# Rebalancing the FFN norm across engines: gained tiles and the rstd copy move to ScalarE, and the final square sum is seeded without a memset

A Trainium2 kernel in raw Bass, reviewed for correctness before it was run.

## The reference

~~~python
import jax, jax.numpy as jnp
from jax import lax
import numpy as np
D_MODEL = 1024
BATCH = 1
SEQ = 512
DEPTH = 1
DEC_BATCH = 1
DEC_SEQ = 64
PAST_LEN = 256
CHUNK = 64
Q_BLOCK = 128
N_MEM = 256
FOX_HEADS = 8
FOX_HEAD_DIM = 64
FOX_WIDTH = FOX_HEADS * FOX_HEAD_DIM
MLA_HEADS = 8
MLA_NOPE_DIM = 64
MLA_ROPE_DIM = 32
MLA_V_DIM = 64
MLA_WIDTH = MLA_HEADS * MLA_V_DIM
MLA_Q_RANK = 384
MLA_KV_RANK = 256
MIX_WIDTH = FOX_WIDTH + MLA_WIDTH
MEM_HEADS = 4
MEM_HEAD_DIM = 128
MEM_WIDTH = MEM_HEADS * MEM_HEAD_DIM
D_FF = -(-8 * D_MODEL // (3 * 256)) * 256
ROPE_THETA = 10000.0
RMS_EPS = 1e-6
FORGET_BIAS_INIT = 3.0
FOX_SCALE = FOX_HEAD_DIM ** -0.5
MLA_SCALE = (MLA_NOPE_DIM + MLA_ROPE_DIM) ** -0.5
MEM_SCALE = MEM_HEAD_DIM ** -0.5
IN_SPLITS = (FOX_WIDTH, FOX_WIDTH, FOX_WIDTH, FOX_HEADS, MLA_Q_RANK, MLA_KV_RANK, MLA_ROPE_DIM)
IN_WIDTH = 3 * FOX_WIDTH + FOX_HEADS + MLA_Q_RANK + MLA_KV_RANK + MLA_ROPE_DIM
kernel_name = "hybrid_fox_mla_streaming_step"
def rms_norm(x, g):
    xf = x.astype(jnp.float32)
    y = xf * lax.rsqrt(jnp.mean(xf * xf, axis=-1, keepdims=True) + RMS_EPS)
    return (y * g.astype(jnp.float32)).astype(x.dtype)
def rope_tables(pos):
    half = MLA_ROPE_DIM // 2
    inv = ROPE_THETA ** (-jnp.arange(half, dtype=jnp.float32) / half)
    ang = pos.astype(jnp.float32)[:, None] * inv[None, :]
    return jnp.cos(ang), jnp.sin(ang)
def apply_rope(x, cos, sin):
    xf = x.astype(jnp.float32)
    x1, x2 = jnp.split(xf, 2, axis=-1)
    return jnp.concatenate([x1 * cos - x2 * sin, x2 * cos + x1 * sin], axis=-1).astype(x.dtype)
def attend(q, k, v, q_pos, k_pos, scale, unit, q_bias=None, k_bias=None):
    s = jnp.einsum("bqhd,bkhd->bhqk", q, k).astype(jnp.float32) * scale
    if q_bias is not None:
        s = s + jnp.swapaxes(q_bias, 1, 2)[..., :, None] - jnp.swapaxes(k_bias, 1, 2)[..., None, :]
    visible = (k_pos[None, :] // unit) <= (q_pos[:, None] // unit)
    s = jnp.where(visible, s, -jnp.inf)
    p = jax.nn.softmax(s, axis=-1).astype(v.dtype)
    return jnp.einsum("bhqk,bkhd->bqhd", p, v)
def attend_blocks(q, k, v, q_pos, k_pos, scale, unit, q_bias=None, k_bias=None):
    B, T, H, dk = q.shape
    nb = T // Q_BLOCK
    qb = jnp.swapaxes(q.reshape(B, nb, Q_BLOCK, H, dk), 0, 1)
    pb = q_pos.reshape(nb, Q_BLOCK)
    if q_bias is None:
        out = lax.map(lambda a: attend(a[0], k, v, a[1], k_pos, scale, unit), (qb, pb))
    else:
        bb = jnp.swapaxes(q_bias.reshape(B, nb, Q_BLOCK, H), 0, 1)
        out = lax.map(lambda a: attend(a[0], k, v, a[1], k_pos, scale, unit, a[2], k_bias), (qb, pb, bb))
    return jnp.swapaxes(out, 0, 1).reshape(B, T, H, v.shape[-1])
def project_mixers(h, pos, w_in, b_f, g_cq, w_uq, g_ckv):
    B, T, _ = h.shape
    z = h @ w_in
    offs = np.cumsum(IN_SPLITS)[:-1].tolist()
    q_f, k_f, v_f, f_logit, c_q, c_kv, k_r = jnp.split(z, offs, axis=-1)
    fox_q = q_f.reshape(B, T, FOX_HEADS, FOX_HEAD_DIM)
    fox_k = k_f.reshape(B, T, FOX_HEADS, FOX_HEAD_DIM)
    fox_v = v_f.reshape(B, T, FOX_HEADS, FOX_HEAD_DIM)
    logf = jax.nn.log_sigmoid((f_logit + b_f).astype(jnp.float32))
    cos, sin = rope_tables(pos)
    q_m = (rms_norm(c_q, g_cq) @ w_uq).reshape(B, T, MLA_HEADS, MLA_NOPE_DIM + MLA_ROPE_DIM)
    q_nope, q_rope = jnp.split(q_m, [MLA_NOPE_DIM], axis=-1)
    mla_q = jnp.concatenate([q_nope, apply_rope(q_rope, cos[:, None, :], sin[:, None, :])], axis=-1)
    ckv = rms_norm(c_kv, g_ckv)
    kr = apply_rope(k_r, cos, sin)
    return fox_q, fox_k, fox_v, logf, mla_q, ckv, kr
def mla_keys_values(ckv, kr, w_ukv):
    B, S, _ = ckv.shape
    kv = (ckv @ w_ukv).reshape(B, S, MLA_HEADS, MLA_NOPE_DIM + MLA_V_DIM)
    k_nope, v = jnp.split(kv, [MLA_NOPE_DIM], axis=-1)
    k = jnp.concatenate([k_nope, jnp.broadcast_to(kr[:, :, None, :], (B, S, MLA_HEADS, MLA_ROPE_DIM))], axis=-1)
    return k, v
def memory_kv(mem, g_mem_src, w_mk, w_mv):
    B, M, _ = mem.shape
    m = rms_norm(mem, g_mem_src)
    return ((m @ w_mk).reshape(B, M, MEM_HEADS, MEM_HEAD_DIM),
            (m @ w_mv).reshape(B, M, MEM_HEADS, MEM_HEAD_DIM))
def trunk_layer(x, pos, mem_k, mem_v, past, w):
    (g_mix, w_in, b_f, g_cq, w_uq, g_ckv, w_ukv, g_fox_out, g_mla_out, w_o,
     g_mem, w_mq, w_mo, g_ffn, w_gate, w_up, w_down) = w
    B, T, _ = x.shape
    h = rms_norm(x, g_mix)
    fox_q, fox_k, fox_v, logf, mla_q, ckv, kr = project_mixers(h, pos, w_in, b_f, g_cq, w_uq, g_ckv)
    if past is None:
        cum = jnp.cumsum(logf, axis=1)
        fox_o = attend_blocks(fox_q, fox_k, fox_v, pos, pos, FOX_SCALE, 1, cum, cum)
        mk, mv = mla_keys_values(ckv, kr, w_ukv)
        mla_o = attend_blocks(mla_q, mk, mv, pos, pos, MLA_SCALE, CHUNK)
    else:
        c_fk, c_fv, c_lf, c_ckv, c_kr = past
        P = c_fk.shape[1]
        k_pos = jnp.arange(P + T, dtype=jnp.int32)
        cum = jnp.cumsum(jnp.concatenate([c_lf.astype(jnp.float32), logf], axis=1), axis=1)
        fox_o = attend(fox_q, jnp.concatenate([c_fk, fox_k], axis=1), jnp.concatenate([c_fv, fox_v], axis=1),
                       pos, k_pos, FOX_SCALE, 1, cum[:, P:], cum)
        mk, mv = mla_keys_values(jnp.concatenate([c_ckv, ckv], axis=1), jnp.concatenate([c_kr, kr], axis=1), w_ukv)
        mla_o = attend(mla_q, mk, mv, pos, k_pos, MLA_SCALE, CHUNK)
    mixed = jnp.concatenate([rms_norm(fox_o.reshape(B, T, FOX_WIDTH), g_fox_out),
                             rms_norm(mla_o.reshape(B, T, MLA_WIDTH), g_mla_out)], axis=-1)
    x = x + mixed @ w_o
    q = (rms_norm(x, g_mem) @ w_mq).reshape(B, T, MEM_HEADS, MEM_HEAD_DIM)
    s = jnp.einsum("bqhd,bmhd->bhqm", q, mem_k).astype(jnp.float32) * MEM_SCALE
    p = jax.nn.softmax(s, axis=-1).astype(mem_v.dtype)
    o = jnp.einsum("bhqm,bmhd->bqhd", p, mem_v).reshape(B, T, MEM_WIDTH)
    x = x + o @ w_mo
    hf = rms_norm(x, g_ffn)
    x = x + (jax.nn.silu(hf @ w_gate) * (hf @ w_up)) @ w_down
    return x, (fox_k, fox_v, logf, ckv, kr)
def setup_inputs(seed: int = 0) -> dict:
    key = jax.random.key(seed)
    ks = iter(jax.random.split(key, 40))
    f32 = jnp.float32
    def nrm(shape, scale=1.0):
        return jax.random.normal(next(ks), shape, f32) * scale
    def gain(n):
        return 1.0 + nrm((DEPTH, n), 0.02)
    L = DEPTH
    return {
        "x_prompt": nrm((BATCH, SEQ, D_MODEL)),
        "x_sample": nrm((DEC_BATCH, DEC_SEQ, D_MODEL)),
        "mem_prompt": nrm((BATCH, N_MEM, D_MODEL)),
        "cache_fox_k": nrm((L, DEC_BATCH, PAST_LEN, FOX_HEADS, FOX_HEAD_DIM)),
        "cache_fox_v": nrm((L, DEC_BATCH, PAST_LEN, FOX_HEADS, FOX_HEAD_DIM)),
        "cache_fox_logf": jax.nn.log_sigmoid(FORGET_BIAS_INIT + nrm((L, DEC_BATCH, PAST_LEN, FOX_HEADS))),
        "cache_mla_ckv": nrm((L, DEC_BATCH, PAST_LEN, MLA_KV_RANK)),
        "cache_mla_kr": nrm((L, DEC_BATCH, PAST_LEN, MLA_ROPE_DIM)),
        "cache_mem_k": nrm((L, DEC_BATCH, N_MEM, MEM_HEADS, MEM_HEAD_DIM)),
        "cache_mem_v": nrm((L, DEC_BATCH, N_MEM, MEM_HEADS, MEM_HEAD_DIM)),
        "g_mix": gain(D_MODEL),
        "w_in": nrm((L, D_MODEL, IN_WIDTH), D_MODEL ** -0.5),
        "b_f": FORGET_BIAS_INIT + nrm((L, FOX_HEADS), 0.1),
        "g_cq": gain(MLA_Q_RANK),
        "w_uq": nrm((L, MLA_Q_RANK, MLA_HEADS * (MLA_NOPE_DIM + MLA_ROPE_DIM)), MLA_Q_RANK ** -0.5),
        "g_ckv": gain(MLA_KV_RANK),
        "w_ukv": nrm((L, MLA_KV_RANK, MLA_HEADS * (MLA_NOPE_DIM + MLA_V_DIM)), MLA_KV_RANK ** -0.5),
        "g_fox_out": gain(FOX_WIDTH),
        "g_mla_out": gain(MLA_WIDTH),
        "w_o": nrm((L, MIX_WIDTH, D_MODEL), MIX_WIDTH ** -0.5),
        "g_mem_src": gain(D_MODEL),
        "w_mk": nrm((L, D_MODEL, MEM_WIDTH), D_MODEL ** -0.5),
        "w_mv": nrm((L, D_MODEL, MEM_WIDTH), D_MODEL ** -0.5),
        "g_mem": gain(D_MODEL),
        "w_mq": nrm((L, D_MODEL, MEM_WIDTH), D_MODEL ** -0.5),
        "w_mo": nrm((L, MEM_WIDTH, D_MODEL), MEM_WIDTH ** -0.5),
        "g_ffn": gain(D_MODEL),
        "w_gate": nrm((L, D_MODEL, D_FF), D_MODEL ** -0.5),
        "w_up": nrm((L, D_MODEL, D_FF), D_MODEL ** -0.5),
        "w_down": nrm((L, D_FF, D_MODEL), D_FF ** -0.5),
        "g_final": 1.0 + nrm((D_MODEL,), 0.02),
    }
def reference(x_prompt, x_sample, mem_prompt, cache_fox_k, cache_fox_v, cache_fox_logf,
              cache_mla_ckv, cache_mla_kr, cache_mem_k, cache_mem_v,
              g_mix, w_in, b_f, g_cq, w_uq, g_ckv, w_ukv, g_fox_out, g_mla_out, w_o,
              g_mem_src, w_mk, w_mv, g_mem, w_mq, w_mo, g_ffn, w_gate, w_up, w_down, g_final):
    t_p = x_prompt.shape[1]
    t_s = x_sample.shape[1]
    past_len = cache_fox_k.shape[2]
    pos_p = jnp.arange(t_p, dtype=jnp.int32)
    pos_s = past_len + jnp.arange(t_s, dtype=jnp.int32)
    xp, xs = x_prompt, x_sample
    rows_p, rows_s, mem_p = [], [], []
    for l in range(DEPTH):
        w = (g_mix[l], w_in[l], b_f[l], g_cq[l], w_uq[l], g_ckv[l], w_ukv[l], g_fox_out[l], g_mla_out[l], w_o[l],
             g_mem[l], w_mq[l], w_mo[l], g_ffn[l], w_gate[l], w_up[l], w_down[l])
        mk_p, mv_p = memory_kv(mem_prompt, g_mem_src[l], w_mk[l], w_mv[l])
        xp, rp = trunk_layer(xp, pos_p, mk_p, mv_p, None, w)
        past = (cache_fox_k[l], cache_fox_v[l], cache_fox_logf[l], cache_mla_ckv[l], cache_mla_kr[l])
        xs, rs = trunk_layer(xs, pos_s, cache_mem_k[l], cache_mem_v[l], past, w)
        rows_p.append(rp)
        rows_s.append(rs)
        mem_p.append((mk_p, mv_p))
    y_prompt = rms_norm(xp, g_final)
    y_sample = rms_norm(xs, g_final)
    p_fox_k = jnp.stack([r[0] for r in rows_p])
    p_fox_v = jnp.stack([r[1] for r in rows_p])
    p_fox_logf = jnp.stack([r[2] for r in rows_p])
    p_mla_ckv = jnp.stack([r[3] for r in rows_p])
    p_mla_kr = jnp.stack([r[4] for r in rows_p])
    p_mem_k = jnp.stack([m[0] for m in mem_p])
    p_mem_v = jnp.stack([m[1] for m in mem_p])
    s_fox_k = jnp.stack([r[0] for r in rows_s])
    s_fox_v = jnp.stack([r[1] for r in rows_s])
    s_fox_logf = jnp.stack([r[2] for r in rows_s])
    s_mla_ckv = jnp.stack([r[3] for r in rows_s])
    s_mla_kr = jnp.stack([r[4] for r in rows_s])
    return (y_prompt, y_sample, p_fox_k, p_fox_v, p_fox_logf, p_mla_ckv, p_mla_kr, p_mem_k, p_mem_v,
            s_fox_k, s_fox_v, s_fox_logf, s_mla_ckv, s_mla_kr)
_drawn_inputs = setup_inputs
def setup_inputs(seed=0):
    import zlib
    import numpy as np
    out = dict(_drawn_inputs(seed))
    spreads = {}
    factors = {'g_cq': 5.288,
     'g_ckv': 3.034,
     'g_fox_out': 5.478,
     'g_mla_out': 5.395,
     'g_mem_src': 2.948,
     'g_mem': 8.0,
     'g_ffn': 5.029,
     'g_final': 7.551,
     'cache_mla_ckv': 8.0,
     'cache_mla_kr': 4.365}
    for name, (base, spread) in spreads.items():
        noise = np.random.default_rng([zlib.crc32(name.encode()), seed]).standard_normal(out[name].shape)
        drawn = base * np.exp(spread * noise) if base else spread * noise
        out[name] = __import__('jax').numpy.asarray(drawn.astype(out[name].dtype))
    for name, factor in factors.items():
        out[name] = (out[name] * factor).astype(out[name].dtype)
    return out
~~~

## The kernel before

This version passed the check below.

Parts that the change does not touch are left out, as marked.

~~~python
from contextlib import ExitStack
import numpy as np
import concourse.bass as bass
from concourse import mybir
F32 = mybir.dt.float32
F32R = mybir.dt.float32r
BF16 = mybir.dt.bfloat16
ALU = mybir.AluOpType
ACT = mybir.ActivationFunctionType
AX = mybir.AxisListType.X
D = 1024
TP, TS = 512, 64
T = TP + TS
HT = T // 2
PAST = 256
NK = TP + PAST + TS
HK = NK // 2
H, HD = 8, 64
QR, KVR, RD = 384, 256, 32
NM, MH, MD = 256, 4, 128
FF = 2816
KT = D // 128
FT = FF // 128
TT = 5
WB = 1024
FOX_SCALE = HD ** -0.5
MLA_SCALE = (HD + RD) ** -0.5
MEM_SCALE = MD ** -0.5
EPS = 1e-6
BIG = 3.0e38
MASKED = -1.0e30
B_G, B_CQ2, B_CKV, B_V, B_QK = 0, 4, 5, 7, 11
B_UQ = (19, 21, 22, 24)
B_KV = (20, 23)
B_WOF, B_MK, B_WOM, B_MV, B_MQ = (25, 26, 28, 30), (27, 29, 31, 33), (32, 34, 36, 38), (35, 37, 39, 41), (40, 42, 43, 44)
B_MO = 45
B_FRONT = 49
BLOCK_COLS = [768 if b < 4 or b in B_UQ else 1024 for b in range(B_FRONT)]
BLOCK_AT = [sum(BLOCK_COLS[:b]) for b in range(B_FRONT + 1)]
DOWN_K = (8, 8, 6)
TICKS = 80
LAST = 96
QK_AT = (1, 3, 5, 7, 10, 12, 15, 17, 20, 22)
UQ_AT = (25, 34, 38, 48, 50, 56, 64, 70)
KP_AT = (30, 40, 54, 60)
V_AT = ((27, 32, 33, 42, 43, 44, 45), (52, 53, 58, 62, 63, 66, 67))
RB_AT = (23, 28, 36, 46, 68, 74, 80, 86)
FC_AT = 59
FR_AT = 72
WO_AT = (76, 78, 82, 84, 88, 90, 92, 94)
CHUNKS = sorted([t + k for t in UQ_AT + KP_AT + RB_AT + WO_AT + (FR_AT,) for k in (0, 1)]
# ... lines 52 to 55 left out
FILLER_END = {14: QK_AT[1], 15: QK_AT[3], 16: QK_AT[5], 17: QK_AT[7], 18: QK_AT[9], 19: UQ_AT[1] + 1, 20: V_AT[0][6], 21: UQ_AT[3] + 1, 22: UQ_AT[5] + 1, 23: V_AT[1][6],
              24: UQ_AT[7] + 1, 25: WO_AT[1] + 1, 26: WO_AT[3] + 1, 28: WO_AT[5] + 1, 30: WO_AT[7] + 1}
G_MIX, G_CQ, G_CKV, G_OUT, G_MEM, G_FFN, G_FIN, G_SRC, G_BF = 0, 8, 11, 13, 21, 29, 37, 45, 53
C_GAIN, C_ID, C_TABQ, C_TABK, C_MASK = 0, 64, 192, 192 + T, 192 + 2 * T
C_END = C_MASK + 256
S_EPS, S_RCM, S_RC2, S_T10, S_F10, S_NMAX, S_SUM, S_RI, S_COL, S_RCC, S_MCOL, S_MRC = (
    0, 1, 6, 11, 21, 31, 36, (56, 80), 66, 71, 76, 78)
S_LSD, S_LRC = S_SUM, S_SUM + 10
def tok(tt):
    return 128 if tt < 4 else TS
def build(nc, i_, o_, cum_dram):
# ... lines 67 to 187 left out
    with ExitStack() as ctx:
        ps = ctx.enter_context(nc.psum_tensor("ps", [128, 8, 512], F32))
        flat = ps[:, :, :].rearrange("p a b -> p (a b)")
        def sem(name):
            return ctx.enter_context(nc.semaphore(name))
# ... lines 193 to 265 left out
        PAIR_QK = (3, 0, 1, 2, 3, 0, 1, 2)
        PAIR_WOM = (3, 0, 1, 3, 0, 1, 3, 0)
        PAIR_MQ = (3, 0, 2, 2)
        PAIR_MO = (2, 1, 0, 3, 2, 1, 0, 3)
        P_AT = (0, 128, 384, 768, 1280)
# ... lines 271 to 283 left out
        T_OF = {0: 2, 1: 3, 2: 1, 3: 4}
        t_hi = [th[0][:, :, :], th[1][:, :, :], th[2][:, :, :], hhi[:, 0:4, x_high]]
        t_lo = [tl[0][:, :, :], tl[1][:, :, :], tl[2][:, :, :], hlo[:, 0:4, x_high]]
        W_X = [(t[:, 0:4, x_low], l[:, 0:4, x_low]) for t, l in ((hhi, hlo),)] + [(hhi[:, 4:8, x_low], hlo[:, 4:8, x_low])] \
            + [(t_hi[n], t_lo[n]) for n in range(4)] + [(hhi[:, 4:8, x_high], hlo[:, 4:8, x_high])]
        W_T = {2: 17, 3: 18, 4: 19, 5: 20}
        NW = FT - 2
        DOWN = [(m, c) for c in range(3) for m in range(2)] + [(m, c) for m in range(2, KT) for c in range(3)]
        DOWN_W = [128 * DOWN_K[c] for m, c in DOWN]
        V_S, V_G1, V_U2, V_U3, V_L2, V_L3, V_UH, V_U4, V_L4, V_U1, V_G2, V_GR, V_L6, V_HID = 1, 5, 6, 7, 8, 9, 10, 11, 12, 13, 14, 15, 16, 17
        V_OVER = {V_G1: 1, V_U2: 2, V_U3: 3, V_UH: 4, V_U4: 5, V_U1: 6, V_G2: 7, V_GR: 8, V_HID: 9}
        V_0, V_N = 8, 17
        V_LAST = V_0 + V_N * (NW - 1)
        W_FREE = {1: V_G2, 2: V_U2, 3: V_U3, 4: V_U4, 5: V_U1}
        W_SUM = {2: 1, 3: 3, 4: 0, 6: 2}
        W_LOW = {2: V_L2, 3: V_L3, 4: V_L4, 6: V_L6}
        W_POOL = {0: 1, 1: 2, 5: 3}
        W_BANK = (0, 1, 2, 3, 4, 5, 1)
# ... lines 302 to 362 left out
        def _(pe):
# ... lines 364 to 697 left out
            query(0, 0, 8, lambda k: pe.wait_ge(r_lo, k + 1))
            pe.wait_ge(r_acc, 7)
            columns(2, sqacc).then_inc(n_col, 1)
            memory_values(3)
            pe.wait_ge(n_rc, 4)
            spread(rows2(2), small[:, S_RCC:S_RCC + 5], range(TT)).then_inc(n_row, 1)
            pe.wait_ge(r_acc, 7)
            query(1, 0, 8)
            def mscores(s):
# ... lines 707 to 711 left out
                if s < 2:
                    pe.wait_ge(n_rs, 4)
                else:
                    pe.wait_ge(m_ex, s - 1)
# ... lines 716 to 774 left out
            QUERY_AT = {0: (2, 0, 1), 1: (2, 1, 2), 2: (2, 2, 3), 3: (2, 3, 4), 4: (2, 4, 5), 5: (2, 5, 6), 6: (2, 6, 8),
# ... lines 776 to 798 left out
            for c in range(4):
                pe.wait_ge(g_lo, c + 1)
                pe.wait_ge(r_x, 8 + (7, 6, 5, 8)[c])
                if c == 2:
                    pe.wait_ge(n_rs, 5)
                for k in range(KT):
                    if c == 0:
                        pe.wait_ge(r_lo, 8 + k + 1)
                    if c == 1 and k == 4:
                        pe.wait_ge(n_rc, 5)
                        for tt in range(TT):
                            bank, at = (4 + tt, HT) if tt < 4 else (7, HT + 128)
                            mm = spread(ps[:, bank, at:512], small[:, S_RCC:S_RCC + 5], range(tt, tt + 1))
                        mm.then_inc(n_row, 1)
                    for half in range(2):
                        cc = slice(half * HT, half * HT + HT)
# ... lines 815 to 817 left out
                if c == 0:
                    pe.wait_ge(r_acc, 7 + 7)
                    pe.wait_ge(r_x, 8 + 8)
                    columns(7, sqacc, at=HT + 192).then_inc(n_col, 1)
            def seven(p):
                for j in range(7):
# ... lines 824 to 854 left out
                        pe.wait_ge(s_hidlo, t + 1)
                    for half in range(2):
                        cc = slice(half * HT, half * HT + HT)
                        mm = product(ps[:, 4 * (m % 2) + 2 + half, 0:HT], [ffw(n, lo, DOWN_K[c], 128)[:, k, :] for lo in (0, 1)],
                                     [h_tile(t)[:, cc], hidlo[:, t, cc]], t == 0, t == FT - 1)
                if k1 == DOWN_K[c]:
                    mm.then_inc(g_used, 1)
            pe.wait_ge(w_vec, V_LAST + V_OVER[V_U3])
            for c in range(2):
                for k in range(0, DOWN_K[c], 2):
                    down_part(2 * c, k, k + 2)
                    down_part(2 * c + 1, k, k + 2)
            for n in range(4, 3 * KT - 3):
                m, c = DOWN[n]
                if m >= 2 and c == 0:
                    pe.wait_ge(r_x, 16 + m - 1)
                down_part(n, 0, DOWN_K[c])
            def last_columns(half):
                pe.wait_ge(r_acc, 14 + 8 + half)
                for n in range(3):
                    at = half * HT + 96 * n
                    mm = nc.tensor.matmul(ps[0:96, 4 + half, n:n + 1], sqacc[:, at:at + 96], ones[:, 0:1], start=True, stop=True)
                mm.then_inc(n_col, 1)
            def last_rows(half):
                pe.wait_ge(n_rc, 6 + half)
                for n in range(3):
                    at = S_LRC + 3 * half + n
                    mm = nc.tensor.transpose(ps[:, half, 96 * n:96 * n + 96], small[0:96, at:at + 1].to_broadcast([96, 128]),
                                             ident[0:96, 0:96])
                mm.then_inc(n_row, 1)
            pe.wait_ge(r_x, 16 + KT - 2)
            for half in range(2):
                cc = slice(half * HT, half * HT + HT)
                for c in range(3):
                    n, kn = 3 * (KT - 1) + c, DOWN_K[c]
                    if half == 0:
                        pe.wait_ge(g_lo, 4 + 3 * NW + n + 1)
# ... lines 892 to 906 left out
        def _(act):
# ... lines 908 to 922 left out
            for j in range(KT):
                act.wait_ge(s_x[j], 16)
                activation(hhi[:, j, :], xs[:, j, :], scale=gains[:, G_MIX + j:G_MIX + j + 1]).then_inc(s_hhi, 1)
                if j == 0:
                    act.wait_ge(f_load[0], 16)
# ... lines 928 to 930 left out
                if j == 1:
                    activation(sqacc[:, 0:T], xs[:, 0, :], ACT.Square).then_inc(s_sq, 1)
                elif j > 1:
                    need(act, s_acc, j - 3)
                    activation(tmp2[:, (j - 1) % 2, :], xs[:, j - 1, :], ACT.Square).then_inc(s_sq, 1)
            act.wait_ge(s_acc, 5)
            activation(tmp2[:, 1, :], xs[:, 7, :], ACT.Square).then_inc(s_sq, 1)
            split(3)
            split(4)
            act.wait_ge(s_gdone, 2)
            activation(halves(cqhi[:, 0, :]), two(0), scale=gains[:, G_CQ:G_CQ + 1]).then_inc(s_cqhi, 1)
            activation(halves(sq2[:, 0:T]), two(0), ACT.Square).then_inc(s_cqsq, 1)
            used(act, 3)
            activation(halves(cqhi[:, 1, :]), two(1), scale=gains[:, G_CQ + 1:G_CQ + 2]).then_inc(s_cqhi, 1)
            act.wait_ge(s_acc, 7)
            activation(halves(tmp2[:, 0, :]), two(1), ACT.Square).then_inc(s_cqsq, 1)
            split(5)
            act.wait_ge(n_col, 1)
            deviation(small[:, S_RCM:S_RCM + 5], ps[:, 0, 0:5], D).then_inc(n_sd, 1)
            used(act, B_CQ2)
            activation(halves(cqhi[:, 2, :]), two(3), scale=gains[:, G_CQ + 2:G_CQ + 3]).then_inc(s_cqhi, 1)
            activation(halves(tmp2[:, 1, :]), two(3), ACT.Square).then_inc(s_cqsq, 1)
            split(6)
            for j in range(2):
                used(act, B_CKV + j)
                activation(halves(ckvf[:, j, 0:T]), two((1, 3)[j])).then_inc(s_kvev, 1)
                if j == 0:
                    activation(halves(sqacc[:, 0:T]), two(1), ACT.Square).then_inc(s_kvsq, 1)
                    split(7)
                else:
                    act.wait_ge(s_cqacc, 1)
                    activation(halves(tmp2[:, 0, :]), two(3), ACT.Square).then_inc(s_kvsq, 1)
            split(8)
            split(9)
# ... lines 965 to 967 left out
            act.wait_ge(s_cv, 48)
            act.wait_ge(s_init, 2)
            for t in (5, 6):
                activation(va[:, :, t, :, :], vst[:, t, :].rearrange("p (g h e) -> p g h e", g=2, h=4)).then_inc(s_vhi, 1)
# ... lines 972 to 1027 left out
            def high(j):
                act.wait_ge(s_fev, nth(RB_AT[j] + 1) + 1)
                activation(hhi[:, j, :], out_of(j), scale=gains[:, G_OUT + j:G_OUT + j + 1]).then_inc(s_ohi, 1)
                if j == 0:
                    act.wait_ge(x_qlo, H)
                    act.wait_ge(x_qdup, H)
                    activation(sqacc[:, 0:T], out_of(j), ACT.Square).then_inc(s_osq, 1)
                elif j == 4:
                    act.wait_ge(s_fdone, nth(FC_AT) + 1)
                    activation(sqacc[:, 0:T], out_of(j), ACT.Square).then_inc(s_osq, 1)
                else:
                    if j == 1:
# ... lines 1040 to 1042 left out
                    need(act, s_oacc, j - 2 if j < 4 else j - 3)
                    activation(tmp2[:, j % 2, :], out_of(j), ACT.Square).then_inc(s_osq, 1)
            HIGH_AT = (26, 31, 41, 51, 71, 77, 83, 89)
            QUERY_HI_AT = {1: 2, 2: 3, 9: 4, 10: 5, 19: 6, 20: 7}
            KEY_HI_AT = {5: 2, 6: 3, 14: 4, 15: 5, 23: 6, 28: 7}
            SPLIT_AT = {2: 16, 4: 17, 8: 18, 13: 19, 18: 20, 23: 21, 36: 22, 46: 23, 52: 24, 59: 25, 68: 26, 73: 27, 82: 28, 86: 29,
                        87: 30, 92: 31, 93: 32}
            for s in range(LAST + 1):
# ... lines 1051 to 1090 left out
                if s in (70, 71):
                    k = 4 * (s - 70)
                    act.wait_ge(s_qk, 70)
                    activation(msq[:, k:k + 4, :].rearrange("p a b -> p (a b)"), memf[:, k:k + 4, :].rearrange("p a b -> p (a b)"),
                               ACT.Square).then_inc(s_mmact, 1)
                if 74 <= s < 82:
                    k = s - 74
                    activation(memh[:, k, :], memf[:, k, :], scale=gains[:, G_SRC + k:G_SRC + k + 1]).then_inc(s_mmact, 1)
            def memory_key_hi(m):
                act.wait_ge(s_mkev, m + 1)
# ... lines 1101 to 1106 left out
            for m in range(8):
                act.wait_ge(r_x, m + 1)
                if m == 0:
                    activation(sqacc[:, 0:T], xa[:, 0, :], ACT.Square).then_inc(r_sq, 1)
                else:
                    need(act, r_acc, m - 2)
                    activation(two(PAIR_WOM[m]), halves(xa[:, m, :]), ACT.Square).then_inc(r_sq, 1)
                if m < 4:
                    activation(hhi[:, m, :], xa[:, m, :], scale=gains[:, G_MEM + m:G_MEM + m + 1]).then_inc(r_hi, 1)
                if m == 1:
                    split(35)
# ... lines 1118 to 1127 left out
            for m in range(4, 8):
                activation(hhi[:, m, :], xa[:, m, :], scale=gains[:, G_MEM + m:G_MEM + m + 1]).then_inc(r_hi, 1)
            split(41)
            split(42)
# ... lines 1132 to 1137 left out
            for t in range(2):
                activation(vmf[:, t, :], ps[:, 4 + t, :], scale=small[:, S_MRC + t:S_MRC + t + 1]).then_inc(s_mvev, 1)
            split(44)
            act.wait_ge(s_mqev, 2)
# ... lines 1142 to 1170 left out
            for m in range(8):
                act.wait_ge(r_x, 8 + m + 1)
                if m == 0:
                    activation(sqacc[:, 0:T], xb[:, 0, :], ACT.Square).then_inc(r_sq, 1)
                else:
                    need(act, r_acc, 7 + m - 2)
                    activation(tmp2[:, m % 2, :], xb[:, m, :], ACT.Square).then_inc(r_sq, 1)
                activation(hhi[:, m, :], xb[:, m, :], scale=gains[:, G_FFN + m:G_FFN + m + 1]).then_inc(r_hi, 1)
                if m == 1:
                    split(48)
                elif m == 2:
                    act.wait_ge(s_out, 32)
                    part(0)
                elif m == 4:
                    used(act, 46)
                    part(1)
                elif m == 6:
                    used(act, 47)
                    part(2)
            used(act, 48)
            part(3)
            act.wait_ge(n_col, 5)
            deviation(small[:, S_COL:S_COL + 5], ps[:, 7, HT + 192:HT + 197], D).then_inc(n_sd, 1)
            def t_high(n):
                act.wait_ge(t_f, T_OF[n])
                activation(t_hi[n], tf[:, T_OF[n] - 1, :, :]).then_inc(r_hi, 1)
            def op_high(j, p):
                raw = w_raw(p)
                if p == (0, None):
                    act.wait_ge(g_used, (1, 1, 2, 2, 3, 3, 4)[j])
                else:
                    reach(act, g_used, 4 + j + 1, 7, back(p))
                if j in (0, 1, 5):
                    act.wait_ge(w_load[p[0] % 2], 32 * (p[0] // 2 + 1)) if p[1] is None else \
                        act.wait_ge(w_load[p[0] % 2], p[1] * 32 + 32 * (p[0] // 2 + 1))
                    src = raw[:, 1, 512:1024] if j == 5 else raw[:, 0, 512 * j:512 * j + 512]
                else:
                    n = W_SUM[j]
                    sums_done(act, n, p)
                    src = ss[:, n, :]
                    if j == 4:
                        src = first_sum(p)
# ... lines 1213 to 1226 left out
            def gate_silu(q):
                if q == (NW - 1, None):
                    act.wait_ge(w_vec, V_LAST + 8)
                else:
                    reach(act, w_vec, V_0 + V_GR, V_N, q)
                activation(tmp2[:, 0, :], tmp2[:, 0, :], ACT.Silu).then_inc(w_copy, 2 if q[1] is None else 1)
            def early_silu(t):
                act.wait_ge(s_gr, t + 1)
                activation(tmp2[:, 0, :], tmp2[:, 0, :], ACT.Silu).then_inc(s_silu, 1)
            first = (0, None)
            early_silu(0)
# ... lines 1238 to 1263 left out
            G_END = 4 + 7 * NW
# ... lines 1265 to 1284 left out
            down_part(2)
            gate_silu(last)
            for t in range(8, 12):
                hid_high(t)
            down_part(3)
            for t in range(12, 21):
                hid_high(t)
            act.wait_ge(w_vec, V_LAST + 9)
            hid_high(21)
            for m in range(KT):
                for c in range(3):
                    n = 3 * m + c + 4
                    if n < KT * len(DOWN_K):
                        down_part(n)
                if m == KT - 2:
                    activation(small[0:96, S_LSD:S_LSD + 1], small[0:96, S_EPS:S_EPS + 1], ACT.Sqrt)
                if m < KT - 1:
                    act.wait_ge(r_x, 16 + m + 1)
                    need(act, r_acc, 14 + m)
                    activation(tmp2[:, 0, :], xb[:, m, :], ACT.Square).then_inc(r_sq, 1)
            for half in range(2):
                cc = slice(half * HT, half * HT + HT)
                act.wait_ge(r_x, 16 + KT + half)
                act.wait_ge(r_acc, 14 + KT - 1)
                activation(tmp2[:, 0, cc], xb[:, KT - 1, cc], ACT.Square).then_inc(r_sq, 1)
                act.wait_ge(n_col, 6 + half)
                activation(small[0:96, S_LSD + 3 * half:S_LSD + 3 * half + 3], ps[0:96, 4 + half, 0:3], ACT.Sqrt,
                           bias=small[0:96, S_EPS:S_EPS + 1], scale=1.0 / D).then_inc(n_sd, 1)
        @block.vector
        def _(dve):
            v = nc.vector
            def gain(g, j):
                return gains[:, g + j:g + j + 1]
            v.memset(ones[:, :], 1.0)
            v.memset(small[:, 1:96], 1.0)
            v.memset(sqacc[:, T:TT * 128], 1.0)
            v.memset(sq2[:, T:TT * 128], 1.0)
            v.memset(probs[0:TS, P_AT[4] + 320:P_AT[4] + 384], 0.0)
            v.memset(small[:, S_EPS:S_EPS + 1], EPS).then_inc(s_init, 1)
            def add_square(j):
                dve.wait_ge(s_sq, j + 1)
                need(dve, s_acc, j - 1)
                v.tensor_tensor(sqacc[:, 0:T], sqacc[:, 0:T], tmp2[:, j % 2, :], ALU.add).then_inc(s_acc, 1)
            dve.wait_ge(z_hi, 1)
            v.tensor_tensor(wlo[:, 0, 0:384], wraw[:, 0, 0:384], f(whi[:, 0, 0:384]), ALU.subtract).then_inc(z_lo, 1)
# ... lines 1330 to 1338 left out
            dve.wait_ge(s_hlo, KT)
            v.memset(vst[64:128, 6, :], 0.0).then_inc(s_init, 1)
            def cq_low(j, pair):
                dve.wait_ge(s_cqhi, j + 1)
# ... lines 1343 to 1345 left out
            def cq_add(j):
                dve.wait_ge(s_cqsq, j + 1)
                need(dve, s_cqacc, j - 1)
                v.tensor_tensor(sq2[:, 0:T], sq2[:, 0:T], tmp2[:, j - 1, :], ALU.add).then_inc(s_cqacc, 1)
            cq_low(0, 0)
            cq_low(1, 1)
# ... lines 1352 to 1361 left out
            cq_add(2)
            dve.wait_ge(n_row, 1)
            v.tensor_copy(rstd[:, :], rows2(0)).then_inc(n_rs, 1)
            dve.wait_ge(n_rs, 1)
            ta, tb = vst[64:96, 0:2, 0:HT], vst[64:96, 2:4, 0:HT]
            za, zb = tabk[0:8, :], ncum[:, 0:T]
            v.tensor_tensor(halves(za), two(2)[0:8], halves(rstd[0:8, :]), ALU.mult).then_inc(s_f, 1)
            v.tensor_tensor(tabk[64:128, :], tabk[64:128, :], rstd[64:128, :], ALU.mult).then_inc(s_kr, 1)
            dve.wait_ge(s_f, 1)
            v.tensor_scalar(za, za, gains[0:8, G_BF:G_BF + 1], None, ALU.add).then_inc(s_kr, 1)
            dve.wait_ge(s_kr, 1)
            v.tensor_tensor(ta, two(2)[64:96], halves(tabk[64:96, :]), ALU.mult).then_inc(s_krt, 1)
# ... lines 1374 to 1381 left out
            dve.wait_ge(s_kvsq, 2)
            v.tensor_tensor(sqacc[:, 0:T], sqacc[:, 0:T], tmp2[:, 0, :], ALU.add).then_inc(s_kvacc, 1)
            dve.wait_ge(s_ccol, 1)
            dve.wait_ge(s_rc2, 1)
# ... lines 1386 to 1445 left out
            for i in range(3):
# ... lines 1447 to 1457 left out
                else:
                    v.tensor_tensor(halves(kt[:, 0:T]), two(pair), halves(rstd[:, :]), ALU.mult).then_inc(s_qkev, 1)
                    key_dup(0)
                    key_dup(1)
# ... lines 1462 to 1550 left out
            REST_AT = {5: 17, 9: 18, 14: 19, 19: 20, 24: 21, 37: 22, 47: 23, 53: 24, 60: 25, 69: 26, 75: 27, 83: 28, 87: 29, 88: 30, 93: 31, 94: 32}
            LOW_AT = (27, 32, 42, 52, 72, 78, 84, 90)
            QUERY_DUP_AT = {1: 2, 2: 3, 9: 4, 10: 5, 19: 6, 20: 7}
            MEMORY_LO_AT = (75, 76, 77, 80, 81, 82, 83, 84)
            KEY_DUP_AT = {5: 2, 6: 3, 14: 4, 15: 5, 23: 6, 26: 7}
            for s in range(LAST + 1):
# ... lines 1557 to 1588 left out
                if s == 91:
                    dve.wait_ge(n_row, 2)
                    v.tensor_copy(rmem[:, :], ps[:, 5, 0:NM]).then_inc(n_rs, 1)
                if s in (92, 93):
                    dve.wait_ge(n_rs, 2)
                    memory_key(s - 92)
                if s == 95:
# ... lines 1596 to 1603 left out
                if s in MEMORY_LO_AT:
                    k = MEMORY_LO_AT.index(s)
                    dve.wait_ge(s_mmact, 2 + k + 1)
                    v.scalar_tensor_tensor(meml[:, k, :], memf[:, k, :], gain(G_SRC, k), f(memh[:, k, :]),
                                           ALU.mult, ALU.subtract).then_inc(s_mmlo, 1)
            dve.wait_ge(n_row, 3)
            dve.wait_ge(s_xa1, 16)
            v.tensor_copy(rstd[:, :], rows2(4)).then_inc(n_rs, 1)
            memory_key(2)
            dve.wait_ge(n_rs, 3)
            def low2(m):
                dve.wait_ge(r_hi, m + 1)
                v.scalar_tensor_tensor(hlo[:, m, :], xa[:, m, :], gain(G_MEM, m), f(hhi[:, m, :]),
                                       ALU.mult, ALU.subtract).then_inc(r_lo, 1)
            def square_sum(m, at, count, source=None):
                dve.wait_ge(r_sq, at + m + 1)
                need(dve, r_acc, count + m - 1)
                v.tensor_tensor(halves(sqacc[:, 0:T]), halves(sqacc[:, 0:T]), source or halves(tmp2[:, m % 2, :]), ALU.add)\
                    .then_inc(r_acc, 1)
            for m in range(8):
                if m % 2:
# ... lines 1625 to 1627 left out
                if m > 0:
                    dve.wait_ge(r_x, m)
                v.tensor_tensor(two(PAIR_WOM[m]), two(PAIR_WOM[m]), halves(rstd[:, :]), ALU.mult).then_inc(s_wmt, 1)
                dve.wait_ge(s_wmt, m + 1)
                v.tensor_tensor(halves(xa[:, m, :]), halves(xa[:, m, :]), two(PAIR_WOM[m]), ALU.add).then_inc(r_x, 1)
# ... lines 1633 to 1641 left out
            def norm_rows(nth_, bank):
                dve.wait_ge(n_sd, nth_)
                v.reciprocal(small[:, S_RCC:S_RCC + 5], small[:, S_COL:S_COL + 5]).then_inc(n_rc, 1)
                dve.wait_ge(n_row, nth_)
                v.tensor_copy(rstd[:, :], rows2(bank)).then_inc(n_rs, 1)
                dve.wait_ge(n_rs, nth_)
            norm_rows(4, 2)
            def query(h):
# ... lines 1650 to 1693 left out
            for m in range(8):
                if m % 2:
                    used(dve, B_MO + m // 2)
                else:
                    dve.wait_ge(s_gdone, 7 + m // 2)
                v.tensor_tensor(halves(xb[:, m, :]), two(PAIR_MO[m]), halves(xa[:, m, :]), ALU.add).then_inc(r_x, 1)
                if m >= 1:
                    low3(m - 1)
# ... lines 1702 to 1705 left out
            def t_sum(n, a, b):
                dve.wait_ge(x_hf, KT)
                if n in (2, 4):
                    dve.wait_ge(t_f, n - 1 if n == 2 else 2)
# ... lines 1710 to 1714 left out
            def early_gate(t):
                dve.wait_ge(g_used, 2 * t + 1)
                v.tensor_tensor(halves(gt), two(2 * t), halves(rstd[:, :]), ALU.mult).then_inc(s_gr, 1)
            def early_hidden(t):
                dve.wait_ge(g_used, 2 * t + 2)
# ... lines 1720 to 1729 left out
                if p != (0, None):
                    reach(dve, w_vec, V_0 - V_N, V_N, p)
                    reach(dve, w_copy, -2, 3, p)
                    a21 = p_a21
                v.tensor_tensor(first_sum(p), a21, a22, ALU.add).then_inc(w_vec, 1)
                sums_done(dve, 0, p)
                v.tensor_tensor(ss[:, 1, :], first_sum(p), a11, ALU.subtract).then_inc(w_vec, 1)
                sums_done(dve, 1, p)
                v.tensor_tensor(ss[:, 2, :], a12, ss[:, 1, :], ALU.subtract).then_inc(w_vec, 1)
                v.tensor_tensor(ss[:, 3, :], a11, a21, ALU.subtract).then_inc(w_vec, 1)
            def op_rest(j, p):
                reach(dve, g_hi, 4 + j + 1, 7, p)
                src = first_sum(p) if j == 4 else ss[:, W_SUM[j], :]
                v.tensor_tensor(w_operand(1, j), src, f(w_operand(0, j)), ALU.subtract).then_inc(w_vec, 1)
            first = (0, None)
            dve.wait_ge(n_sd, 5)
            v.reciprocal(small[:, S_RCC:S_RCC + 5], small[:, S_COL:S_COL + 5]).then_inc(n_rc, 1)
            weight_sums(first)
            dve.wait_ge(n_row, 5)
            v.tensor_copy(rstd[:, 0:TP].rearrange("p (a b) -> p a b", a=4), ps[:, 4:8, HT:HT + 128])
            v.tensor_copy(rstd[:, TP:T], ps[:, 7, HT + 128:HT + 192]).then_inc(n_rs, 1)
            dve.wait_ge(n_rs, 5)
            early_gate(0)
            early_hidden(0)
            t_sum(1, hf[:, 0:4, x_high], hf[:, 0:4, x_low])
            t_sum(2, hf[:, 4:8, x_high], tf[:, 0, :, :])
            t_sum(3, hf[:, 4:8, x_high], hf[:, 0:4, x_high])
            t_sum(4, hf[:, 4:8, x_low], tf[:, 1, :, :])
            op_rest(2, first)
            t_rest(0)
            op_rest(3, first)
            t_rest(1)
            early_gate(1)
            t_rest(2)
            op_rest(4, first)
            early_hidden(1)
            t_rest(3)
            op_rest(6, first)
            v.memset(sqacc[:, 0:T], 0.0).then_inc(s_init, 1)
            def own(p, step):
                if p == (NW, None):
                    dve.wait_ge(w_vec, V_LAST + V_OVER[step])
                else:
                    reach(dve, w_vec, V_0 - V_N + step, V_N, p)
            def gate_low(p, q):
                reach(dve, w_copy, 2, 3, q)
                reach(dve, g_used, 4 + 2, 7, q)
                reach(dve, w_vec, V_0 - V_N, V_N, p)
                v.tensor_tensor(gt[:, x_low], ps[:, 1, 0:HT], pp[:, 0, :], ALU.add).then_inc(w_vec, 1)
            def second(p, q):
                reach(dve, g_used, 4 + 3, 7, q)
                v.tensor_tensor(pp[:, 1, :], ps[:, 2, 0:HT], pp[:, 0, :], ALU.add).then_inc(w_vec, 1)
            def third(p, q):
                reach(dve, g_used, 4 + 4, 7, q)
                own(p, V_U2)
                v.tensor_tensor(pp[:, 2, :], ps[:, 3, 0:HT], pp[:, 1, :], ALU.add).then_inc(w_vec, 1)
            def up_high(p, q):
# ... lines 1787 to 1796 left out
            def hidden(p, q):
# ... lines 1798 to 1800 left out
                own(p, V_G2)
                v.tensor_tensor(gt, gt, rstd[:, :], ALU.mult).then_inc(w_vec, 1)
                if p != (NW, None):
                    op_rest(6, p)
# ... lines 1805 to 1828 left out
            second(over, last)
            hid_rest(0)
            hid_rest(1)
            third(over, last)
            hid_rest(2)
            up_high(over, last)
            hid_rest(3)
            up_low(over, last)
            hidden(over, last)
            for t in range(5, FT):
                hid_rest(t)
            def residual(m, count, cols, src, scale):
                v.tensor_tensor(scale(ut[:, cols]), src, scale(rstd[:, cols]), ALU.mult).then_inc(s_dsc, 1)
                dve.wait_ge(s_dsc, count + 1)
                v.tensor_tensor(xb[:, m, cols], xb[:, m, cols], ut[:, cols], ALU.add).then_inc(r_x, 1)
            def squares(count, cols):
                dve.wait_ge(r_x, 16 + count + 1)
                dve.wait_ge(r_sq, 16 + count + 1)
                dve.wait_ge(s_init, 3)
                need(dve, r_acc, 14 + count)
                v.tensor_tensor(sqacc[:, cols], sqacc[:, cols], tmp2[:, 0, cols], ALU.add).then_inc(r_acc, 1)
            for m in range(KT - 1):
                dve.wait_ge(g_used, 4 + 7 * NW + (5 + m if m < 2 else 3 * m + 3))
                residual(m, m, slice(0, T), two(2 * (m % 2) + 1), halves)
                squares(m, slice(0, T))
            def reciprocals(half):
                dve.wait_ge(n_sd, 6 + half)
                v.reciprocal(small[0:96, S_LRC + 3 * half:S_LRC + 3 * half + 3], small[0:96, S_LSD + 3 * half:S_LSD + 3 * half + 3])\
                    .then_inc(n_rc, 1)
            def outputs(half, tiles):
                cc = slice(half * HT, half * HT + HT)
                dve.wait_ge(n_row, 6 + half)
                for j in tiles:
                    v.scalar_tensor_tensor(xb[:, j, cc], xb[:, j, cc], gain(G_FIN, j), ps[:, half, 0:HT], ALU.mult, ALU.mult)\
                        .then_inc(s_y, 1)
            dve.wait_ge(d_half, 1)
            residual(KT - 1, KT - 1, x_low, ps[:, 6, 0:HT], lambda a: a)
            squares(KT - 1, x_low)
            reciprocals(0)
            outputs(0, range(4))
            dve.wait_ge(g_used, 4 + 7 * NW + 3 * KT)
            residual(KT - 1, KT, x_high, ps[:, 7, 0:HT], lambda a: a)
            outputs(0, range(4, 6))
# ... lines 1872 to 1876 left out
        def _(pool):
# ... lines 1878 to 1927 left out
            REST_AT = {2: 16}
            HIGH_AT = (26, 31, 41, 51, 71, 77, 83, 89)
            QUERY_LO_AT = {1: 2, 2: 3, 9: 4, 10: 5, 19: 6, 20: 7}
            KEY_LO_AT = {5: 2, 6: 3, 14: 4, 15: 5, 23: 6, 28: 7}
            RB_BUILD = (12, 26, 31, 41, 51, 70, 76, 82)
            KR_AT = (30, 32, 37, 42)
            for s in range(LAST + 1):
# ... lines 1935 to 1964 left out
                if s - 1 in HIGH_AT and s not in (HIGH_AT[0] + 1, HIGH_AT[4] + 1):
                    j = HIGH_AT.index(s - 1)
                    pool.wait_ge(s_osq, j + 1)
                    need(pool, s_oacc, j - 1 if j < 4 else j - 2)
                    g.tensor_tensor(sqacc[:, 0:T], sqacc[:, 0:T], tmp2[:, j % 2, :], ALU.add).then_inc(s_oacc, 1)
            def memory_key_lo(m):
                pool.wait_ge(s_mkhi, m + 1)
# ... lines 1972 to 1981 left out
            memory_key_lo(3)
            rest(41)
            rest(42)
            for b in range(43, 49):
                rest(b)
            def remainder(c):
                pool.wait_ge(g_hi, c + 1)
                g.tensor_tensor(ffw(c, 1, 1, WB)[:, 0, :], wraw[:, c % 2, :], f(ffw(c, 0, 1, WB)[:, 0, :]), ALU.subtract)\
                    .then_inc(g_lo, 1)
            def gained(m):
                pool.wait_ge(r_x, 8 + m + 1)
                g.tensor_scalar(hf[:, m, :], xb[:, m, :], gains[:, G_FFN + m:G_FFN + m + 1], None, ALU.mult).then_inc(x_hf, 1)
            for m in range(3):
                gained(m)
            remainder(0)
            gained(3)
            gained(4)
            remainder(1)
            gained(5)
            gained(6)
            remainder(2)
            gained(7)
            remainder(3)
            def op_low(j, p):
                raw = w_raw(p)
                reach(pool, g_hi, 4 + j + 1, 7, p)
                src = raw[:, 1, 512:1024] if j == 5 else raw[:, 0, 512 * j:512 * j + 512]
                g.tensor_tensor(w_operand(1, j), src, f(w_operand(0, j)), ALU.subtract).then_inc(g_lo, 1)
            def step(p):
                for j in W_POOL:
                    op_low(j, p)
            step((0, None))
            with pool.Fori(0, NW // 2 - 1) as i:
                for e in range(2):
                    step((1 + e, i))
            step((NW - 1, None))
            for n in range(KT * len(DOWN_K)):
                w = DOWN_W[n]
                pool.wait_ge(g_hi, 4 + 7 * NW + n + 1)
                g.tensor_tensor(ffw(n, 1, 1, w)[:, 0, :], (wraw2, wraw)[n % 4 // 2][:, n % 2, 0:w], f(ffw(n, 0, 1, w)[:, 0, :]),
                                ALU.subtract).then_inc(g_lo, 1)
        @block.sync
        def _(sp):
# ... lines 2025 to 2030 left out
            def packed(name, k):
                return i_[name].rearrange("p (k n) -> p k n", k=k)
            sp.dma_start(gains[:, :], i_["consts"][:, C_GAIN:C_GAIN + 64]).then_inc(s_gain, 16)
            sp.dma_start(wraw[:, 0, 0:384], i_["w_front"][:, 0:384]).then_inc(z_load, 16)
            x_tile(0, xs)
# ... lines 2036 to 2047 left out
            for b in range(4, 8):
                load(b)
            sp.wait_ge(s_init, 2)
            sp.wait_ge(s_sq, KT)
            cv = packed("fox_v", 3)
# ... lines 2053 to 2081 left out
            for c in range(4):
                gate_sums(c)
            def new_keys(p, ready, count):
                sp.wait_ge(ready, count)
                sp.dma_start(o_["fox_k"][:, T * p:T * p + T], kt[:, 0:T]).then_inc(s_kst[p], 16)
            def past_keys(p):
# ... lines 2088 to 2286 left out
OUTS = dict(y=(128, KT * T), fox_k=(128, 4 * T), fox_v=(128, TT * 512), logf=(H, T), ckv=(128, 2 * T), kr=(RD, T),
            mem_k=(128, MH * NM), mem_v=(128, 2 * 512))
def kernel(x_prompt, x_sample, mem_prompt, cache_fox_k, cache_fox_v, cache_fox_logf, cache_mla_ckv, cache_mla_kr,
# ... lines 2290 to 2297 left out
    i_ = {k: nc.dram_tensor(k, a.shape, F32, kind="ExternalInput").ap() for k, a in ins.items()}
    o_ = {k: nc.dram_tensor("out_" + k, shape, F32, kind="ExternalOutput").ap() for k, shape in OUTS.items()}
    cum = nc.dram_tensor("gate_sums", (H, 3, NK), F32, kind="Internal").ap()
# ... lines 2301 to 2304 left out
~~~

## The change

The change takes work off GpSimd and VectorE around the feed-forward block. ScalarE now computes the last three gained tiles `hf[:, 5:8]` and copies the broadcast reciprocal norm from PSUM into `rstd`, so VectorE can build the first weight sums meanwhile. For the final norm, ScalarE writes the first square directly into `sqacc`. That removes the zero memset and one VectorE accumulation, and every later `r_acc` threshold drops by one.

~~~diff
--- before.py
+++ after.py
@@ -869,9 +869,9 @@
                 if m >= 2 and c == 0:
                     pe.wait_ge(r_x, 16 + m - 1)
                 down_part(n, 0, DOWN_K[c])
             def last_columns(half):
-                pe.wait_ge(r_acc, 14 + 8 + half)
+                pe.wait_ge(r_acc, 13 + 8 + half)
                 for n in range(3):
                     at = half * HT + 96 * n
                     mm = nc.tensor.matmul(ps[0:96, 4 + half, n:n + 1], sqacc[:, at:at + 96], ones[:, 0:1], start=True, stop=True)
                 mm.then_inc(n_col, 1)
@@ -1186,12 +1186,17 @@
                     part(1)
                 elif m == 6:
                     used(act, 47)
                     part(2)
+            for m in range(5, 8):
+                activation(hf[:, m, :], xb[:, m, :], scale=gains[:, G_FFN + m:G_FFN + m + 1]).then_inc(x_hf, 1)
             used(act, 48)
             part(3)
             act.wait_ge(n_col, 5)
             deviation(small[:, S_COL:S_COL + 5], ps[:, 7, HT + 192:HT + 197], D).then_inc(n_sd, 1)
+            act.wait_ge(n_row, 5)
+            activation(rstd[:, 0:TP].rearrange("p (a b) -> p a b", a=4), ps[:, 4:8, HT:HT + 128])
+            activation(rstd[:, TP:T], ps[:, 7, HT + 128:HT + 192]).then_inc(n_rs, 1)
             def t_high(n):
                 act.wait_ge(t_f, T_OF[n])
                 activation(t_hi[n], tf[:, T_OF[n] - 1, :, :]).then_inc(r_hi, 1)
             def op_high(j, p):
@@ -1299,14 +1304,15 @@
                 if m == KT - 2:
                     activation(small[0:96, S_LSD:S_LSD + 1], small[0:96, S_EPS:S_EPS + 1], ACT.Sqrt)
                 if m < KT - 1:
                     act.wait_ge(r_x, 16 + m + 1)
-                    need(act, r_acc, 14 + m)
-                    activation(tmp2[:, 0, :], xb[:, m, :], ACT.Square).then_inc(r_sq, 1)
+                    if m > 1:
+                        act.wait_ge(r_acc, 13 + m)
+                    activation(tmp2[:, 0, :] if m else sqacc[:, 0:T], xb[:, m, :], ACT.Square).then_inc(r_sq, 1)
             for half in range(2):
                 cc = slice(half * HT, half * HT + HT)
                 act.wait_ge(r_x, 16 + KT + half)
-                act.wait_ge(r_acc, 14 + KT - 1)
+                act.wait_ge(r_acc, 13 + KT - 1)
                 activation(tmp2[:, 0, cc], xb[:, KT - 1, cc], ACT.Square).then_inc(r_sq, 1)
                 act.wait_ge(n_col, 6 + half)
                 activation(small[0:96, S_LSD + 3 * half:S_LSD + 3 * half + 3], ps[0:96, 4 + half, 0:3], ACT.Sqrt,
                            bias=small[0:96, S_EPS:S_EPS + 1], scale=1.0 / D).then_inc(n_sd, 1)
@@ -1744,11 +1750,8 @@
             first = (0, None)
             dve.wait_ge(n_sd, 5)
             v.reciprocal(small[:, S_RCC:S_RCC + 5], small[:, S_COL:S_COL + 5]).then_inc(n_rc, 1)
             weight_sums(first)
-            dve.wait_ge(n_row, 5)
-            v.tensor_copy(rstd[:, 0:TP].rearrange("p (a b) -> p a b", a=4), ps[:, 4:8, HT:HT + 128])
-            v.tensor_copy(rstd[:, TP:T], ps[:, 7, HT + 128:HT + 192]).then_inc(n_rs, 1)
             dve.wait_ge(n_rs, 5)
             early_gate(0)
             early_hidden(0)
             t_sum(1, hf[:, 0:4, x_high], hf[:, 0:4, x_low])
@@ -1764,9 +1767,8 @@
             op_rest(4, first)
             early_hidden(1)
             t_rest(3)
             op_rest(6, first)
-            v.memset(sqacc[:, 0:T], 0.0).then_inc(s_init, 1)
             def own(p, step):
                 if p == (NW, None):
                     dve.wait_ge(w_vec, V_LAST + V_OVER[step])
                 else:
@@ -1843,15 +1845,15 @@
                 v.tensor_tensor(xb[:, m, cols], xb[:, m, cols], ut[:, cols], ALU.add).then_inc(r_x, 1)
             def squares(count, cols):
                 dve.wait_ge(r_x, 16 + count + 1)
                 dve.wait_ge(r_sq, 16 + count + 1)
-                dve.wait_ge(s_init, 3)
-                need(dve, r_acc, 14 + count)
+                dve.wait_ge(r_acc, 13 + count)
                 v.tensor_tensor(sqacc[:, cols], sqacc[:, cols], tmp2[:, 0, cols], ALU.add).then_inc(r_acc, 1)
             for m in range(KT - 1):
                 dve.wait_ge(g_used, 4 + 7 * NW + (5 + m if m < 2 else 3 * m + 3))
                 residual(m, m, slice(0, T), two(2 * (m % 2) + 1), halves)
-                squares(m, slice(0, T))
+                if m:
+                    squares(m, slice(0, T))
             def reciprocals(half):
                 dve.wait_ge(n_sd, 6 + half)
                 v.reciprocal(small[0:96, S_LRC + 3 * half:S_LRC + 3 * half + 3], small[0:96, S_LSD + 3 * half:S_LSD + 3 * half + 3])\
                     .then_inc(n_rc, 1)
@@ -1996,12 +1998,9 @@
             remainder(0)
             gained(3)
             gained(4)
             remainder(1)
-            gained(5)
-            gained(6)
             remainder(2)
-            gained(7)
             remainder(3)
             def op_low(j, p):
                 raw = w_raw(p)
                 reach(pool, g_hi, 4 + j + 1, 7, p)
~~~

## The check

The check is the build for the chip, then a run in the instruction-level simulator with its race detector on. The run must end, and the outputs must be finite and agree with the reference within bounds. The ways it can end:

A. it passes
B. a data race: two accesses to the same memory (SBUF, PSUM or DRAM) that nothing orders, a PSUM bank conflict among them
C. a semaphore race: a wait that different increments can meet, or an increment or clear that is not ordered with a wait and can change what the wait sees
D. deadlock or hang: instructions wait on each other for ever, whether the build finds the cycle, the simulator stops, or the run times out
E. NaN or inf turns up in an output or on the way
F. wrong values: finite, but they differ from the reference by more than the check allows
G. a read of memory that was never written or still holds another tile's data, or an access out of bounds
H. the build refuses the kernel: no space, an operand or instruction that the hardware rules do not allow, or a check of the builder such as low-precision accumulation
I. the chip stops the program with an error

## The review, before the run

**`r_acc` and `r_sq` counts.** The two earlier norms leave `r_acc` at 14. The tail now adds six for m=1..6 and one per half of tile 7, ending at 22.
- `last_columns` waits for 21 and 22, which are the two half sums.
- ScalarE waits for `13 + m` before reusing `tmp2[:, 0, :]` when m>1. At m=2 that is 15, the accumulation of m=1.
- The tile-7 wait is 20, the accumulation of m=6.
- `r_sq` still counts m=0, so `16 + count + 1` remains right. `squares(1)` waits for 18, which covers the direct write to `sqacc` at 17.

**`sqacc` seed.** Its last readers are the PE columns behind `n_col` 5. ScalarE waited for that before `deviation`, and PE had waited for `r_acc` 14. The removed memset was the third `s_init` increment, and the only visible wait for 3 is removed too. Safe.

**`tmp2[:, 0, :]` at m=1.** ScalarE has no `r_acc` wait here. The last user as the gate buffer is covered by `act.wait_ge(w_vec, V_LAST + 9)`, and m=0 no longer writes it. Safe.

**`rstd` moved to ScalarE.** The `n_row` 5 wait follows PE's `n_rc` 5 wait, hence VectorE's reciprocal and all its earlier reads of `rstd`. The second copy increments `n_rs` to 5, and in-order completion covers the first copy. PE holds `c == 2` on `n_rs` 5, so it should not write banks 4–7 during the read. VectorE's `weight_sums(first)` appears to be SBUF only.

**No cycle found.** `n_row` 5 needs `g_lo` 2, `n_col` 5 and `n_sd` 5. All of them come from work ahead of the new ScalarE wait.

**`hf` and `x_hf`.** Five increments come from GpSimd and three from ScalarE. The visible wait is for `KT` = 8, the whole total, so arrival order does not matter. ScalarE has seen `r_x` 16. That follows PE's use of block 48 and so GpSimd's `rest(48)`, so any older tenant of `hf` that GpSimd could overwrite should be equally ordered for ScalarE. A smaller wait on `x_hf` in omitted code is a residual risk.

**`ut` between the first two residuals.** This place deserves the least trust. `residual` writes `ut`, waits for `s_dsc`, then issues the add that reads `ut` and increments `r_x`. Formerly `squares(m, ...)` always followed. Its `dve.wait_ge(r_x, 16 + count + 1)` held VectorE until that add had completed, before the next residual overwrote the single `ut` buffer.

With `if m:`, the call for m=0 is gone and its wait goes with it. `residual(1)` now waits only for `g_used` at `4 + 7 * NW + 6`. That increment comes from down part n=5, which has m=1. PE's `r_x` wait starts at m>=2, and ScalarE calls `down_part(5)` before its own wait for `r_x` 17. No semaphore path therefore leads from the add of residual 0 to the `ut` write of residual 1.

Only VectorE program order separates the two accesses. The data would very likely be right, since n=5 takes PE far longer than one add. The issue is whether the detector accepts an unsynchronised write after read on one engine. This kernel elsewhere guards that hazard explicitly. `dve.wait_ge(r_x, m)` precedes the scaling in the earlier residual loop, and `gate_low` waits on VectorE's own `w_vec` before rewriting `gt`.

**Numerics.** Copying, scaling and seeding with the first square are equivalent to the old forms. Shapes match, and the `activation` forms already appear elsewhere.

Chances: A 0.37, B 0.49, C 0.05, D 0.03, E 0.01, F 0.02, G 0.01, H 0.01, I 0.01.

Forecast: B

## The result

The version failed with a data race.

~~~text
RaceCondition: Single-core race (core 0)
WRITE(tmp2_60) without proper synchronization with prior op READ(tmp2_60) which is DVE instruction #884, but this WRITE is only synchronized with DVE instructions through #883.
Prior Instruction I-8399 : DVE TensorTensor wait:S[s_dsc]>=1 out=[dt.float32@xb_77_set:[[4608, 128], [1, 576]]] in=[dt.float32@xb_77_set:[[4608, 128], [1, 576]], dt.float32@tmp2_60_set+576:[[1152, 128], [1, 576]]] op=AluOpType.add  update:S[r_x]++1
Current Instruction I-8401 : DVE TensorTensor wait:S[g_used]>=150 out=[dt.float32@tmp2_60_set+576:[[1152, 128], [1, 576]]] in=[dt.float32@ps_set+3072:[[4096, 128], [512, 2], [1, 288]], dt.float32@rstd_58_set:[[576, 128], [1, 576]]] op=AluOpType.mult  update:S[s_dsc]++1
~~~

## The repair

A later version passed the same check. Against the failing version:

~~~diff
--- before.py
+++ after.py
@@ -1847,18 +1847,20 @@
                 dve.wait_ge(r_x, 16 + count + 1)
                 dve.wait_ge(r_sq, 16 + count + 1)
                 dve.wait_ge(r_acc, 13 + count)
                 v.tensor_tensor(sqacc[:, cols], sqacc[:, cols], tmp2[:, 0, cols], ALU.add).then_inc(r_acc, 1)
             for m in range(KT - 1):
                 dve.wait_ge(g_used, 4 + 7 * NW + (5 + m if m < 2 else 3 * m + 3))
                 residual(m, m, slice(0, T), two(2 * (m % 2) + 1), halves)
                 if m:
                     squares(m, slice(0, T))
+                else:
+                    dve.wait_ge(r_x, 16 + 1)
             def reciprocals(half):
                 dve.wait_ge(n_sd, 6 + half)
                 v.reciprocal(small[0:96, S_LRC + 3 * half:S_LRC + 3 * half + 3], small[0:96, S_LSD + 3 * half:S_LSD + 3 * half + 3])\
                     .then_inc(n_rc, 1)
             def outputs(half, tiles):
                 cc = slice(half * HT, half * HT + HT)
                 dve.wait_ge(n_row, 6 + half)
                 for j in tiles:
                     v.scalar_tensor_tensor(xb[:, j, cc], xb[:, j, cc], gain(G_FIN, j), ps[:, half, 0:HT], ALU.mult, ALU.mult)\
~~~

## Why

**The fault.** `residual` multiplies into `ut`, waits for `s_dsc`, then issues the add that reads `ut` and increments `r_x`. All the residuals share `ut`. Before the change, `squares(m, slice(0, T))` followed on every trip, and its first line was `dve.wait_ge(r_x, 16 + count + 1)`. That line held VectorE until its own add had completed. The wait for the finished square is the next line, on `r_sq`.

The change seeds `sqacc` directly on ScalarE, so trip m=0 needs no accumulation and the call became:

`if m:`
`    squares(m, slice(0, T))`

For m=0 the wait left together with the accumulation. VectorE then goes from the add of `residual(0, ...)` to the multiply of `residual(1, ...)`, with only the `g_used` wait between.

**Matching the message.**
- The prior instruction is an add with `wait:S[s_dsc]>=1` and `update:S[r_x]++1`. The wait is `dve.wait_ge(s_dsc, count + 1)` at count 0, so this is the add of m=0.
- The current instruction is a multiply with `wait:S[g_used]>=150`. NW is FT - 2 = 20, so `4 + 7 * NW + (5 + m)` at m=1 is 4 + 140 + 6 = 150. This is the first instruction of `residual(1, ...)`.
- Both name `tmp2_60_set+576`, 576 elements of each 1152-element row. It is the multiply's output and the add's second input, so `ut` lies in the second half of `tmp2`.
- The write is "only synchronized with DVE instructions through #883", and the add is #884. This fits the `s_dsc` wait covering the first multiply, with nothing covering the add.

The `g_used` wait cannot supply the order. Count 150 comes from down part n=5, which is `DOWN[5]` = (1, 2). PE's `pe.wait_ge(r_x, 16 + m - 1)` applies only where `m >= 2 and c == 0`. ScalarE calls `down_part(5)` at m=0, c=1, before its own `act.wait_ge(r_x, 16 + m + 1)`.

**The repair.** The added lines are `else:` and `dve.wait_ge(r_x, 16 + 1)`. The add of m=0 is the increment that brings `r_x` to 17, since the two earlier residual passes leave it at 16. VectorE therefore cannot issue the m=1 multiply until the read of `ut` is complete. This is a cure in the checker's terms: it restores a real completion order and does not hide the access. The two other waits in `squares` stay out for m=0. ScalarE's write of the seed raises `r_sq` to 17, and `squares(1, ...)` waits for 18.

**What is not at fault.** The repair leaves everything else as it was, and that version passed. So the new `hf` activations on ScalarE, the `rstd` copy with its `n_rs` increment, the removed memset and the lowered `r_acc` thresholds did not cause the failure.

**Not settled.** No output of the failing version was compared, so whether its values would have been right is not shown.

## On a chip

Harm on a chip is not shown, and looks unlikely because VectorE takes its instructions in order and down part n=5 is PE work that lies between the two `g_used` counts. The Trainium skill's page "VectorE: DVE Perf Modes" measures stale data when an instruction on this engine reads what the instruction just before it wrote with no semaphore between them, but gives no measurement for a write after a read, which is this case.

## The review in hindsight

The review named the fault and the letter. The deciding step was to ask what else the skipped call did: "With `if m:`, the call for m=0 is gone and its wait goes with it." It then ruled out the indirect paths through PE and ScalarE with the `g_used` arithmetic, so only program order was left. The tool reported exactly that pair of accesses.

One piece of its support is weaker than it reads. It cites `dve.wait_ge(r_x, m)` in the earlier residual loop as a guard of the same hazard. Successive trips there work on different PSUM pairs, because `PAIR_WOM` is (3, 0, 1, 3, ...). That wait does not separate a read and a rewrite of one buffer in adjacent trips. The removed wait in `squares` itself, which the review also states and which had stood between each residual's read of `ut` and the next residual's write to the same columns in the passing version, was the better evidence. Leaning more on it would have justified less than 0.37 for a pass.

## What to carry to other kernels

When a change skips a call or makes it conditional, list the waits inside that call and ask what each one ordered besides the call's own work. A wait on an engine's own semaphore may be the only thing that keeps a scratch buffer from being rewritten while the previous reader is in flight. In this run the race detector did not accept program order on VectorE as a substitute. If the work can go but the buffer is still reused, keep the wait that orders the reuse, as the repair does, and check that its increment is still made and its count still right.
